# A change to a kernel

A Trainium2 kernel in Tile. Each change is traced through the code before it is run; then its result is given, and at the end why.

## The inputs

From the reference program:

~~~python
D_MODEL = 1024
BATCH = 1
SEQ = 256
DEPTH = 1
D_CONV = D_MODEL // 2
D_POOL = D_MODEL // 2
D_SC = D_MODEL // 2
CONV_A_K = 31
SC_K = 3
POOL_WINDOWS = (2, 4, 8, 16)
N_POOL_GROUPS = len(POOL_WINDOWS)
POOL_GROUP_DIM = D_POOL // N_POOL_GROUPS
POOL_OUT_DIM = D_MODEL // N_POOL_GROUPS
MAX_WINDOW = max(POOL_WINDOWS)
N_BRANCH = 3
PROJ_SPLITS = (D_CONV, 2 * D_CONV, 2 * D_CONV + D_POOL, 2 * D_CONV + D_POOL + D_SC,
               2 * D_CONV + D_POOL + 2 * D_SC, 2 * D_CONV + D_POOL + 3 * D_SC)
D_IN_PROJ = 2 * D_CONV + D_POOL + 3 * D_SC + N_BRANCH * D_MODEL
N_MEM = 256
XATTN_HEADS = 4
XATTN_HEAD_DIM = D_MODEL // XATTN_HEADS
MOE_GROUPS = 4
EXPERTS_PER_GROUP = 4
N_EXPERTS = MOE_GROUPS * EXPERTS_PER_GROUP
EXPERT_TOP_K = 2
D_EXPERT = D_MODEL // 4
EPS = 1e-6
GRID_W = 64
ATT_HEADS = 8
ATT_KV_HEADS = 2
ATT_HEAD_DIM = 64
ATT_Q_DIM = ATT_HEADS * ATT_HEAD_DIM
ATT_KV_DIM = ATT_KV_HEADS * ATT_HEAD_DIM
ATT_BLOCK = 128
ROPE_THETA = 10000.0
X_HEADS = 4
def setup_inputs(seed=0):
    out = dict(first_inputs(seed))
    for name, value in second_inputs(seed + 1).items():
        if name != "x":
            out[name + "_2"] = value
    return out
def setup_inputs(seed=0):
    import zlib
    import numpy as np
    out = dict(_drawn_inputs(seed))
    spreads = {}
    factors = {'pool_scale': 3.448,
     'norm_x_g': 8.0,
     'norm_mem_g': 3.503,
     'b_rg': 28.109,
     'b_re': 22.265,
     'q_norm_g_2': 8.0,
     'k_norm_g_2': 6.54,
     'conv_b_2': 3.912,
     'hg_lb_2': 2.778,
     'hg_out_norm_g_2': 3.006}
    for name, (base, spread) in spreads.items():
        noise = np.random.default_rng([zlib.crc32(name.encode()), seed]).standard_normal(out[name].shape)
        drawn = base * np.exp(spread * noise) if base else spread * noise
        out[name] = jnp.asarray(drawn.astype(out[name].dtype))
    for name, factor in factors.items():
        out[name] = (out[name] * factor).astype(out[name].dtype)
    return out
~~~

## The kernel

This version passes the check below. Parts that the changes do not touch are left out, as marked.

~~~python
import copy
from contextlib import ExitStack, contextmanager
import numpy as np
import concourse.bacc as bacc
import concourse.bass as bass
import concourse.tile as tile
from concourse import mybir
from concourse.bass_utils import run_bass_kernel_spmd
F32 = mybir.dt.float32
F32R = mybir.dt.float32r
U8 = mybir.dt.uint8
AF = mybir.ActivationFunctionType
# ... lines 13 to 15 left out
P = 128
T = 256
D = 1024
EPS = 1e-6
# ... lines 20 to 94 left out
VOFF = {}
# ... lines 96 to 103 left out
        self.dep = [None] * nk
# ... lines 105 to 110 left out
        self.flat = banks
# ... lines 112 to 117 left out
class Task:
    def __init__(self, gen, prio, ready):
        self.gen, self.prio, self.ready = gen, prio, ready
        self.pe, self.on, self.done, self.busy = False, None, False, False
    def at(self):
# ... lines 123 to 129 left out
class Clock:
# ... lines 131 to 148 left out
    def issue(self, eng, cost, reads, writes, lag=0.0):
# ... lines 150 to 157 left out
        for ap in reads:
# ... lines 159 to 164 left out
            else:
                l.append([lo, hi, end, False, eng])
# ... lines 167 to 172 left out
class Engine:
    BASE = (AF.Copy, AF.Identity, AF.Square)
# ... lines 175 to 192 left out
                    c.func = f
            c.issue(self.key, cost, reads, writes)
            return fn(out, *args, **kw)
        return call
class Net:
# ... lines 198 to 204 stand in the diff
        self.dbg = dbg or {}
        self.c = Clock()
        self.V = Engine(self.c, tc.nc.vector, "dve")
        self.S = Engine(self.c, tc.nc.scalar, "act")
        self.rings = {}
        pool = lambda name, bufs, **kw: ctx.enter_context(tc.tile_pool(name=name, bufs=bufs, **kw))
        self.cpool = pool("const", 1)
        self.stg = pool("stg", self.STG)
        self.wsp = pool("wsp", 4)
        self.big = pool("big", 8)
        self.sml = pool("sml", 3)
        self.ps = pool("ps", 8, space=PSUM)
        self.uid = 0
        self.tasks = []
        self.gowner, self.groups = [], []
# ... lines 220 to 225 stand in the diff
            self.pieces.append((name, nk, nc_, off))
            off += P * nk * nc_
        self.used = self.n_dma = self.n_hi = self.n_lo = 0
        self.stage, self.whi, self.wlo = {}, {}, {}
        self.kept = {"stg": self.stage, "whi": self.whi, "wlo": self.wlo}
# ... lines 231 to 234 left out
    def tile(self, pool, shape, dt, tag, bufs):
# ... lines 236 to 242 left out
        ring.append(name)
# ... lines 244 to 253 left out
    def v4(self, dt=F32):
        return self.t4(dt).rearrange("p (a t) -> p a t", a=4)
# ... lines 256 to 259 left out
    def t8(self, dt=F32):
        return self.tile(self.big, [P, 8, T], dt, "t8", 8)
    def t1(self, w=256):
        return self.tile(self.sml, [P, 256], F32, "t1", 4)[:, :w]
    def t2(self, tag="t2", bufs=2, pool=None):
        return self.tile(pool or self.sml, [P, 2, T], F32, tag, bufs)
    def col(self, w, tag="col", bufs=8):
        return self.tile(self.sml, [P, 16 if tag == "col" else 8], F32, tag, bufs)[:, :w]
    def row(self, tag, bufs=1, pool=None):
        return self.tile(pool or self.sml, [P, T], F32, tag, bufs)
    def vec(self, name, i, n=1):
        o, _ = VOFF[name]
        return self.vecs[:, o + i:o + i + n]
# ... lines 273 to 278 left out
    def spawn(self, gen, prio):
        t = Task(gen, prio, self.now)
        self.tasks.append(t)
        self.tasks.sort(key=lambda x: x.prio)
        return t
# ... lines 284 to 294 left out
    def runnable(self, t, late=False):
        at = t.at()
# ... lines 297 to 301 left out
    def wait(*ts):
        yield None, lambda: max(t.ready for t in ts) if all(t.done for t in ts) else None
    def splits(self, urgent):
        c, f = self.c, self.c.free
        for n, eng, lim, tag in ((self.n_lo, "dve", self.LO - 1, ("wlo", self.LO)),
# ... lines 307 to 312 left out
            at = max(c.when([src] + ([self.whi[n]] if eng == "dve" else [])), self.room(*tag))
# ... lines 314 to 323 left out
    def room(self, tag, bufs):
# ... lines 325 to 346 left out
    def cost(self, n):
        name, nk, nc, _ = self.pieces[n]
        return nk * nc / 1024 * (1.3 if name.startswith("w_e") else 2.7)
    def load(self, most=1 << 30):
        while self.n_dma < min(len(self.pieces), most):
            _, nk, nc, off = self.pieces[self.n_dma]
            w = nk * nc
            if len(self.ringed) < self.STG:
                s = self.tile(self.stg, [P, 1024], F32, "stg", self.STG)[:, :w]
# ... lines 356 to 364 left out
    def lend(self, n):
        self.lending = True
        for _ in range(n):
            t = self.t8().rearrange("p a t -> p (a t)")
            self.spare += [t[:, :1024], t[:, 1024:]]
        self.load()
    def reclaim(self):
        self.lending, self.spare = False, []
    def dma(self, eng, out, in_):
        eng.dma_start(out, in_)
        c = self.c
        at = c.when([], [out])
# ... lines 377 to 392 left out
    def need(self, t, until=None):
        while t is not None and not t.done and not (until and until()):
            if self.advance(t):
                continue
            f = self.c.free
            late = min(f["dve"], f["act"])
            at = [x.at() if x.pe else (x.at() if x is t else max(x.at(), late)) - self.AHEAD
                  for x in self.tasks if x.at() is not None]
            at = [x for x in at if x > self.now]
            if at:
                self.skip = min(at)
            else:
                x = next((x for x in [t] + self.tasks if x.at() is not None), None)
                if x is not None:
                    self.step(x)
                else:
                    self.force()
        self.skip = 0.0
# ... lines 411 to 416 left out
    def bank(self, n=1):
        def free():
            if len(self.live) + n > self.banks:
                return None
            ring, busy = self.rings.get((id(self.ps), "b"), []), self.busy()
            idle = sorted(self.c.used(x) for x in ring if x not in busy)
            k = n - 1 - (8 - len(ring))
            return 0.0 if k < 0 else idle[k] if k < len(idle) else None
        yield "pe", free
        bs = [self.bank_tile() for _ in range(n)]
        return bs[0] if n == 1 else bs
    def acquire(self, tag, n, most):
        yield None, lambda: 0.0 if self.held.get(tag, 0) + n <= most else None
        self.held[tag] = self.held.get(tag, 0) + n
# ... lines 431 to 441 left out
    def unbank(self, *bs):
        for b in bs:
            self.live.remove(b.tensor.name)
    def gtile(self):
        self.banks = self.BANKS
        room = lambda: len(self.busy()) <= 6
# ... lines 448 to 451 left out
    def gbanks(self, n):
        self.groups.append([[], None])
        bs = []
        for _ in range(n):
            bs.append(self.tile(self.ps, [P, 512], F32, "b", 8))
# ... lines 457 to 466 left out
    def take(self, name):
        nm, nk, ncol, _ = self.pieces[self.used]
# ... lines 469 to 478 left out
    def settle(self, aps, out):
        at = self.c.when(aps, out)
        while at > self.now + 0.1 and self.advance():
            pass
    def mm(self, out, lhsT, rhs, start, stop):
        n = size(rhs)
        slow = rhs.dtype == F32
        self.c.issue("pe", max(0.107 if slow else 0.027, 0.0022 + n * (4 if slow else 1) / 2400.0), [lhsT, rhs], [out])
        self.nc.tensor.matmul(out, lhsT, rhs, start=start, stop=stop, skip_group_check=True)
# ... lines 488 to 493 left out
        for _ in range(npc):
# ... lines 495 to 524 left out
        for _ in range(npc):
# ... lines 526 to 545 left out
    def split_hi(self, act, k, n, src):
        self.S.copy(act.hi[:, k:k + n], src)
    def split_lo(self, act, k, n, src):
        self.V.tensor_sub(act.lo[:, k:k + n], src, act.hi[:, k:k + n])
        act.mark(k, n)
    def split(self, *args):
        self.split_hi(*args)
        self.split_lo(*args)
# ... lines 554 to 557 left out
    def warm(self, func):
        self.S.activation(self.scrap, self.eps, func)
    def small(self, w):
        return self.col(w) if w <= 16 else self.t1(w) if w <= 256 else self.t2().rearrange("p a t -> p (a t)")[:, :w]
    def seed(self, ms, w, eps=None, out=None):
        s = self.small(w) if out is None else out
        self.S.activation(s, ms, AF.Abs_reciprocal_sqrt, bias=self.eps if eps is None else eps)
        return s
    def newton(self, out, ms, w, seed, eps=EPS):
        a = self.small(w)
        self.V.scalar_tensor_tensor(a, ms, eps, seed, op0=ALU.add, op1=ALU.mult)
        self.V.scalar_tensor_tensor(a, a, -0.5, seed, op0=ALU.mult, op1=ALU.mult)
        self.V.scalar_tensor_tensor(out, a, 1.5, seed, op0=ALU.add, op1=ALU.mult)
    def rsqrt(self, out, ms, w):
        self.newton(out, ms, w, self.seed(ms, w))
    class Sum:
        def __init__(self, net, tag="acc"):
            self.net, self.acc, self.tag, self.tiles, self.n = net, None, tag, [], 0
        def add(self, x, gain=None, keep=None):
# ... lines 577 to 598 left out
    def rms(self, tiles, r, rc=None):
# ... lines 600 to 614 left out
    def memory(self, mem, gname, act, r=None, rc=None):
        m, st = self.t8(), self.Sum(self, "macc")
# ... lines 617 to 629 left out
        act.dep = [t] * 8
        return (self.rms_task(st, t, None, rc, 2), self.rms_task(st, t, r, None, 6)) if r is not None else t
    def k_proj(self, name, act, g, kT, rt, r):
        ps = self.lin(name, act)
        def ev():
            yield from self.wait(rt)
# ... lines 636 to 639 left out
    def v_proj(self, name, act, g, v, rt, rc):
        ps = self.lin_tok(name, act)
        def ev():
            yield from self.wait(rt)
# ... lines 644 to 647 left out
    def softmax(self, ps, scale, nscale):
        nb, sm, rs = [self.col(2, "smx", 16) for _ in range(3)]
        self.V.tensor_reduce(nb, ps, axis=AX.X, op=ALU.max)
# ... lines 651 to 661 left out
    def scales(self, rt, rc, by):
        sc = [self.col(2, "scl", 4) for _ in range(2)]
        def gen():
            yield from self.wait(rt)
# ... lines 666 to 679 left out
    def xhead(self, h, q, kT, v, out, deps, vdep, sc):
        yield from self.wait(*deps)
# ... lines 682 to 733 left out
        self.ones128 = const("ones128", P, 1.0 / 128)
# ... lines 735 to 753 left out
        for _ in range(self.WARM):
# ... lines 755 to 777 left out
    def mixer(self, raw, rt, r, act, keys, values):
        V, S = self.V, self.S
# ... lines 780 to 782 left out
        def a_ev(g, ps):
            yield from self.wait(rt)
# ... lines 785 to 812 left out
        def conv_c():
            for b in range(4):
                yield from self.wait(*c_done[:b // 2 + 1])
# ... lines 816 to 825 left out
        def cb_ev(ps):
            yield from self.wait(cconv)
# ... lines 828 to 832 left out
        def gates(n=2):
# ... lines 834 to 838 left out
            for _ in range(n):
                ps = self.lin(w, act)
                sg = self.v4()
# ... lines 842 to 846 left out
        def c_out(g, ps):
            yield from self.wait(g2[g][1])
# ... lines 849 to 864 left out
        def pool_task():
            yield from self.wait(ud)
# ... lines 867 to 880 left out
        def p_out(g, ps, dep):
            yield from self.wait(g1[g][1], dep)
# ... lines 883 to 904 left out
        mact = self.new_act()
        def a_out(g, ps):
            yield from self.wait(g0[g][1], mdep[g])
# ... lines 908 to 920 left out
        self.drain(*[t for t in mact.dep[4:5]])
        return mact
    def conv_a(self, apad, done, aact):
        V, S = self.V, self.S
        acc = self.v4()
        for g in range(2):
            yield from self.wait(done[g])
            bs = (2 * g, 2 * g + 1)
# ... lines 929 to 937 left out
        aact.dep[0].prio = 0
# ... lines 939 to 946 left out
        st = self.Sum(self, "macc")
# ... lines 948 to 963 left out
    def residual(self, name, act, gname, turn=0):
        nxt = self.new_act() if gname else None
        st = self.Sum(self)
# ... lines 967 to 985 left out
    def rms_task(self, st, after, r, rc=None, prio=0):
        def gen():
            if after is not None:
                yield from self.wait(after)
# ... lines 990 to 995 left out
        V = self.V
        b4 = lambda t: t.to_broadcast([P, 2, 4])
        mx, oh, im = self.pc(1), self.pc(4), self.pc(1)
        V.tensor_reduce(mx, src, axis=AX.X, op=ALU.max)
        V.tensor_tensor(oh, src, b4(mx), op=ALU.is_ge)
        V.tensor_mul(oh, oh, self.idx4[:, None, :].to_broadcast([P, 2, 4]))
        V.tensor_reduce(im, oh, axis=AX.X, op=ALU.max)
        V.tensor_tensor(oh, oh, b4(im), op=ALU.is_equal)
        return mx, oh
    def route(self, rc, sel):
        V, S = self.V, self.S
        bank = yield from self.bank()
# ... lines 1008 to 1027 left out
        eg, sg = self.pc(4), self.pc(1)
# ... lines 1029 to 1043 left out
        V.tensor_reduce(rk, rm, axis=AX.X, op=ALU.add)
# ... lines 1045 to 1054 left out
        V.tensor_reduce(sg, eg, axis=AX.X, op=ALU.add)
        l2 = self.pc(4)
        V.scalar_tensor_tensor(l2, oh1, -3.0e38, ls, op0=ALU.mult, op1=ALU.add)
        _, oh2 = self.first_max(l2)
        V.tensor_add(oh1, oh1, oh2)
        V.tensor_mul(ex, ex, oh1)
        V.tensor_reduce(s2, ex, axis=AX.X, op=ALU.add)
# ... lines 1062 to 1067 left out
    def slot_scalars(self, out, bank, sels):
        n = len(sels)
        b = bank[:, :8 * n].rearrange("p (g e) -> p g e", g=n)[:, :, 0:5]
# ... lines 1071 to 1075 left out
    def expert_hidden(self, h, sc, e, ea):
        s = self.tile(self.ph[0], [P, T], F32, "hs", 2)
        self.S.activation(s, h[:, 0:T], AF.Silu, scale=sc[:, 0:1])
        self.V.scalar_tensor_tensor(s, h[:, T:2 * T], sc[:, 1 + e:2 + e], s, op0=ALU.mult, op1=ALU.mult)
# ... lines 1080 to 1086 left out
    def new_ea(self, bufs=4):
        return [self.tile(self.ph[0], [P, 2, P], F32R, "mea", bufs) for _ in range(2)]
# ... lines 1089 to 1101 left out
    def overflow(self, xh, xl, loads, room):
        V, S = self.V, self.S
        p = self.ph[0]
        ohg, rk = self.routed
        past = p.tile([P, 2, 1], F32, name="past")
# ... lines 1107 to 1115 stand in the diff
            s, hi, lo = st[:, turn[0]:turn[0] + 1024], hl[:, :1024], hl[:, 1024:]
            off = self.pieces[n][3]
            self.nc.sync.dma_start(s, self.a["wstream"][off:off + P * 1024].rearrange("(p w) -> p w", p=P))
            S.copy(hi, s)
            V.tensor_sub(lo, s, hi)
            return hi, lo
        for g in range(4):
            sel = p.tile([P, 2, P], F32R, tag="osel", name=self.name("osel"))
            selT = p.tile([P, T], F32R, tag="oselT", name=self.name("oselT"))
            for i in range(2):
                V.tensor_scalar(sel[:, i], self.iota, past[:, i], ohg[:, i, g:g + 1], op0=ALU.is_equal, op1=ALU.mult)
            b = bank()
# ... lines 1128 to 1131 left out
            self.slot_scalars(sc, bank(), [sel])
            sc = sc[:, 0, 0:5]
            for k in range(8):
                b = bank()[:, :P]
                self.gather(b, xh, xl, sel, k)
                self.gather_split(xg[:, 0, k], xg[:, 1, k], b, k)
            y = gt().flat
            for e in range(4):
                h, k = bank(), 0
                ups, downs = loads[4 * g + e]
                for n in ups:
                    hi, lo = load(n)
                    k = self.up_mm(h, xg[:, 0], xg[:, 1], [(hi[:, c * 512:(c + 1) * 512], lo[:, c * 512:(c + 1) * 512])
                                                           for c in range(2)], k)
                ea = self.new_ea(2)
                for _ in self.expert_hidden(h, sc, e, ea):
# ... lines 1148 to 1151 left out
            for half in range(2):
                cs = slice(half * 512, half * 512 + 512)
                S.copy(yt[:, 0, cs], y[half])
# ... lines 1155 to 1169 left out
        self.S.activation(hi, ps, AF.Copy, scale=g)
        self.V.scalar_tensor_tensor(lo, ps, g, hi, op0=ALU.mult, op1=ALU.subtract)
    def moe(self, st, xdone, fill):
        V, S = self.V, self.S
        p = self.ph[0]
        rc = self.col(2, "rc", 2)
        rt = self.rms_task(st, xdone[1], None, rc)
# ... lines 1177 to 1180 left out
        def xtok():
            for half in range(2):
                yield from self.wait(xdone[half])
# ... lines 1184 to 1193 left out
        def routing():
            yield from self.wait(rt)
            yield from self.route(rc, sel)
        xt, ro = self.spawn(xtok(), 1), self.spawn(routing(), 0)
        selT = p.tile([P, 4, T], F32R, name="selT")
        xgh, xgl = [p.tile([P, 8, 4 * P], F32R, name=n) for n in ("xgh", "xgl")]
        def scalars():
            yield from self.wait(ro)
            b = yield from self.bank()
            self.slot_scalars(sc, b, [sel[:, :, g] for g in range(4)])
            self.unbank(b)
        def selt():
            yield from self.wait(ro)
            for j in range(2):
                b = yield from self.bank()
# ... lines 1209 to 1214 left out
                self.unbank(b)
        def gathers(k):
            yield from self.wait(ro, xt)
            b = yield from self.bank()
# ... lines 1219 to 1221 left out
            self.unbank(b)
        gd = [self.spawn(gathers(k), 1) for k in range(8)]
        sct, sT = self.spawn(scalars(), 2), self.spawn(selt(), 3)
        self.warm(AF.Exp)
        fill()
        self.drain(ro, xt, *gd, sct, sT)
        while self.tasks:
            self.need(self.tasks[0])
        of = lambda nm, e: [i for i, x in enumerate(PLAN) if x[:2] == (nm, e)]
        loads = [(of("w_e_gu", e), of("w_e_down", e)) for e in range(16)]
# ... lines 1232 to 1238 stand in the diff
                self.overflow(xh, xl, loads, room)
        self.c.__dict__.update(clock)
        self.lend(self.LEND)
        with self.phase("moe1"):
            return self.experts(xgh, xgl, sc, selT)
    def experts(self, xgh, xgl, sc, selT):
        V, S = self.V, self.S
        self.warm(AF.Silu)
        dn = [self.bank_now().rearrange("p (a t) -> p a t", a=2) for _ in range(4)]
        def hidden(e):
# ... lines 1249 to 1251 left out
            for _ in range(4):
# ... lines 1253 to 1257 left out
            t = self.groups[-1][1] = self.spawn(self.expert_hidden(h, sc[:, g], e % 4, ea), 0)
            return ea, t
        def combine(g, y, after):
            yt = self.t8(F32R).rearrange("p a t -> p (a t)").rearrange("p (c d) -> p c d", c=2)
            for j in range(2):
                cs = slice(j * 512, j * 512 + 512)
                S.copy(yt[:, 0, cs], y[j])
                V.tensor_sub(yt[:, 1, cs], y[j], yt[:, 0, cs])
                yield
            for m in range(8):
                if m % 4 == 0:
                    yield "pe", lambda: 0.0 if after is None else after.ready if after.done else None
                for c in range(2):
                    self.mm(dn[m // 2][:, m % 2], yt[:, c, m * P:(m + 1) * P], selT[:, g],
# ... lines 1272 to 1274 left out
        for e in range(16):
            (ea, t), nxt = nxt, hidden(e + 1) if e < 15 else None
            if e == self.BACK:
# ... lines 1278 to 1293 left out
    def block1(self):
# ... lines 1295 to 1300 left out
        raw, act, st, r = self.new_act(), self.new_act(), self.Sum(self), self.row("r", 2)
# ... lines 1302 to 1308 left out
        def start():
            yield from self.wait(rt)
            late = None
            for k in range(0, 8, 2):
                h = self.t2()
                for i in range(2):
                    self.V.scalar_tensor_tensor(h[:, i], x[:, k + i], self.vec("norm_mix_g", k + i), r,
                                                op0=ALU.mult, op1=ALU.mult)
                self.split_hi(act, k, 2, h)
                if late:
                    self.split_lo(*late)
                late = act, k, 2, h
                yield
            self.split_lo(*late)
        pt = self.spawn(parts(), 1)
        raw.dep = [pt] * 8
        rt = self.rms_task(st, pt, r, None, 1)
        act.dep = [self.spawn(start(), 1)] * 8
        rm, rmc = self.row("rm"), self.col(2, "rmc", 1)
        vd, kd, mt, tl = [], [], [], []
        def keys(load):
            if load:
                tl.append(self.new_act())
# ... lines 1332 to 1334 left out
            self.spawn(self.router_gain(), 9)
            tl.extend((self.t8(), self.t8().rearrange("p a t -> p (a t)").rearrange("p (i d) -> p i d", i=2)))
            for g in range(2):
                kd.append(self.k_proj("w_xkv", tl[0], g, tl[1], mt[1], rm))
        def values():
            vd.append(self.v_proj("w_xkv", tl[0], len(vd), tl[2], mt[0], rmc))
        with self.phase("mix", t4=8, pad=2, padw=286):
            mact = self.mixer(raw, rt, r, act, keys, values)
        act, st, xd = self.residual("w_o", mact, "norm_x_g", 4)
        rc = self.col(2, "rc", 2)
        rt = self.rms_task(st, xd[1], None, rc)
        self.show("x1", x)
        with self.phase("xattn", t4=2):
            o = self.xattn("w_xq", act, rt, rc, tl[1], tl[2], kd, vd, values)
            self.drain(*o.dep)
        mem2 = self.new_act()
        self.rm2, self.rmc2 = self.row("rm"), self.col(2, "rmc", 1)
        self.mt2 = self.memory(self.a["memT_2"], "mem_norm_g_2", mem2, self.rm2, self.rmc2)
        _, st, xd = self.residual("w_xo", o, None)
# ... lines 1354 to 1359 stand in the diff
        return dn
    def between(self, dn):
        V, x = self.V, self.x
        gg = self.cpool.tile([P, 8], F32, name="gg")
        V.tensor_mul(gg, self.vec("norm_f_g", 0, 8), self.vec("pre_mix_g_2", 0, 8))
        act = self.new_act()
        st, sg = self.Sum(self), self.Sum(self, "macc")
        r, rc, rf = self.row("r", 2), self.col(2, "rc", 2), self.row("rl")
        def first():
# ... lines 1369 to 1375 left out
            for j in range(4):
                k = 2 * j
                st.add(x[:, k:k + 2])
                sg.add(x[:, k:k + 2], lambda i: self.vec("norm_f_g", k + i))
                yield
            self.warm(AF.Abs_reciprocal_sqrt)
            b, c = bs = yield from self.bank(2)
            self.mean_bc(b[:, :T], st.acc, self.ones1024)
            self.mean_bc(c[:, :T], sg.acc, self.ones1024)
            yield
            def mix(o, w):
                m = self.small(w)
                V.tensor_scalar(m, b[:, o:o + w], EPS, None, op0=ALU.mult)
                V.tensor_add(m, m, c[:, o:o + w])
                return m, self.seed(m, w, self.eps2)
            m, s = mix(0, T)
            self.mean_col(b[:, T:T + 2], st.acc)
            self.mean_col(c[:, T:T + 2], sg.acc)
            self.newton(r, m, T, s, EPS * EPS)
            self.seed(b[:, :T], T, out=rf)
            both.extend((mix(T, 2), bs))
        both = []
        def second():
            yield from self.wait(t)
            (m, s), bs = both
            self.newton(rc, m, 2, s, EPS * EPS)
            yield
            self.newton(rf, bs[0][:, :T], T, rf)
            self.unbank(*bs)
        def scale():
            yield from self.wait(t2)
            for k in range(8):
                V.scalar_tensor_tensor(x[:, k], x[:, k], self.vec("norm_f_g", k), rf, op0=ALU.mult, op1=ALU.mult)
                yield
# ... lines 1410 to 1416 stand in the diff
        flat = lambda t: t.rearrange("p a t -> p (a t)")
        lbv = self.vec("hg_lb_2", 0, 16).rearrange("p (d l b) -> p d l b", d=2, l=2)
        mx = self.col(8).rearrange("p (d b) -> p d b", d=2)
        e = self.col(16).rearrange("p (d l b) -> p d l b", d=2, l=2)
        lb = self.cpool.tile([P, 2, 4], F32, name="lb")
        lbm = self.cpool.tile([P, 2, 4], F32, name="lbm")
        def bounds():
# ... lines 1424 to 1427 left out
            V.tensor_add(lb, e[:, :, 0], e[:, :, 1])
            V.reciprocal(lb, lb)
            V.tensor_mul(lb, lb, e[:, :, 0])
            V.tensor_scalar(lbm, lb, -1.0, 1.0, op0=ALU.mult, op1=ALU.add)
            yield
        bt = self.spawn(bounds(), 3)
        p = self.ph[0]
        w = "w_in_2"
        f, kk, qq = [self.t8().rearrange("p (d a) t -> p d a t", d=2) for _ in range(3)]
        q = self.v4()
        sg = self.v4()
        vt = p.tile([P, 2, 640], F32, name="vt")
        qa, ka = self.v4(), self.row("ka", 1, p)
        def f_ev(d, ps):
            yield from self.wait(rt, bt)
            for s in self.PAIRS:
                V.tensor_mul(f[:, d, s], ps[:, s], self.bc(r, 2))
# ... lines 1445 to 1453 stand in the diff
                V.tensor_mul(dst[:, s], ps[:, s], self.bc(r, 2))
                if fin is not None:
                    S.activation(dst[:, s], dst[:, s], fin)
                yield
        sqs, deps = [], {"v": []}
        def a_ev(ps):
            for s in self.PAIRS:
                S.copy(qa[:, s], ps[:, s])
                sq = self.t2("sq", 2)
                S.activation(sq, ps[:, s], AF.Square)
                sqs.append(sq)
                yield
        deps["a"] = self.evac(a_ev(self.lin(w, act)))
        def k_ev(ps):
            yield from self.wait(rt)
            V.tensor_mul(ka, ps[:, 0], r)
            yield
# ... lines 1471 to 1477 stand in the diff
        def v_ev(g, ps):
            yield from self.wait(rct)
            for i in range(2):
                S.activation(vt[:, i, g * 320:(g + 1) * 320], ps[i][:, :320], AF.Copy, scale=rc[:, i:i + 1])
            yield
        for g in range(2):
            deps["v"].append(self.evac(v_ev(g, self.lin_tok(w, act))))
        def g_ev(ps):
            yield from self.wait(deps["k"])
            V.tensor_mul(sg[:, 3], ps[:, 0], r)
            S.activation(sg, sg, AF.Silu)
# ... lines 1489 to 1491 left out
        mact = self.mact = self.new_act()
        self.need(self.sgd)
        self.banks = self.MORE
        self.need(heads)
        for b in range(4):
            mact.dep[b] = self.pairs[b]
# ... lines 1498 to 1504 stand in the diff
    def gqa(self, qa, ka, vt, deps, sqs, rt, rc):
        V, S = self.V, self.S
        rq, rk = self.v4(), self.row("rk", 1, self.ph[0])[:, None]
        self.pairs, self.mact = [], None
        def pair(b):
            yield from self.acquire("prob", 2, 4)
            bs = yield from self.bank(2)
            sc = [x.rearrange("p (a t) -> p a t", a=2) for x in bs]
            probs = []
            for j in range(2):
                rows = slice(64 * j, 64 * j + 64)
                for i in range(2):
                    self.mm(sc[j][:, i], rq[rows, b, i * P:(i + 1) * P], rk[rows, 0], i == 0, True)
            yield
            for j in range(2):
                p = yield from self.softmax(sc[j], *[t[:, :, b, j] for t in qs])
                probs.append(p)
                self.unbank(bs[j])
                yield
            yield None, lambda: 0.0 if len(deps["v"]) == 2 else None
            yield from self.wait(*deps["v"])
            yield from self.acquire("probT", 2, 2)
            pTs = []
            for j in range(2):
                pT = yield from self.transpose_p(probs[j])
                pTs.append(pT)
                yield
            self.held["prob"] -= 2
            ob = yield from self.bank()
            o = ob[:, :T]
            for j in range(2):
                rows = slice(64 * j, 64 * j + 64)
                for m in range(2):
                    self.mm(o[rows], vt[:, m, 64 * j:64 * j + 64], pTs[j][:, m], m == 0, m == 1)
            self.held["probT"] -= 2
            yield
            S.copy(qa[:, b], o)
            self.unbank(ob)
            yield None, lambda: None if self.mact is None else 0.0
            mact = self.mact
            S.copy(mact.hi[:, b], qa[:, b])
            V.tensor_sub(mact.lo[:, b], qa[:, b], mact.hi[:, b])
            mact.mark(b)
        yield from self.wait(deps["a"], rt)
        b = yield from self.bank()
        ms = b[:, :16].rearrange("p (i b j) -> p i b j", i=2, b=4)
        for n in range(4):
            for i in range(2):
                self.mm(ms[:, i, n], sqs[n // 2][:, n % 2, i * P:(i + 1) * P], self.seg2, n == 0 and i == 0, True)
        yield
        qs = [self.col(16).rearrange("p (i b j) -> p i b j", i=2, b=4) for _ in range(2)]
        fl = [t.rearrange("p i b j -> p i (b j)") for t in qs]
        rb = rc[:, :, None].to_broadcast([P, 2, 8])
# ... lines 1558 to 1560 left out
        self.unbank(b)
        V.tensor_mul(m3, m3, rb)
        self.rsqrt(ri, m2, 16)
        V.tensor_mul(r3, r3, rb)
        V.tensor_scalar(fl[0], r3, 1.0 / 8, None, op0=ALU.mult)
        V.tensor_scalar(fl[1], r3, -1.0 / 8, None, op0=ALU.mult)
        yield
        swap = [i ^ 1 for i in range(32)]
        for n in range(0, 4, 2):
            x, y = qa[:, n:n + 2], rq[:, n:n + 2]
            sw = self.t2()
            V.stream_shuffle(sw, x, swap)
            V.scalar_tensor_tensor(y, x, self.vec("q_norm_g_2", 0), self.bc(self.cos, 2), op0=ALU.mult, op1=ALU.mult)
            V.scalar_tensor_tensor(sw, sw, self.vec("q_norm_sw", 0), self.bc(self.sin, 2), op0=ALU.mult, op1=ALU.mult)
            V.tensor_add(y, y, sw)
            yield
        yield from self.wait(deps["k"])
        sq = self.t2("sq", 2)[:, 0]
        S.activation(sq, ka, AF.Square)
        b = yield from self.bank()
        self.mm(b[:, :T], self.seg64, sq, True, True)
        yield
        rr = self.t1()
        self.rsqrt(rr, b[:, :T], T)
        self.unbank(b)
        V.scalar_tensor_tensor(ka, ka, self.vec("k_norm_g_2", 0), rr, op0=ALU.mult, op1=ALU.mult)
        sw = self.t1()
        V.stream_shuffle(sw, ka, swap)
# ... lines 1589 to 1595 stand in the diff
        yield from self.wait(*deps["f"], deps["q"])
        fl = [flat(f[:, d]) for d in range(2)]
        kf, kb = flat(kk[:, 0]), flat(kk[:, 1])
        qb, qf = flat(qq[:, 0]), flat(qq[:, 1])
        at = self.t8().rearrange("p (i n) t -> p i n t", i=2)
        V.tensor_mul(qf, flat(q), fl[0])
        V.tensor_mul(qb, flat(q), fl[1])
# ... lines 1603 to 1612 left out
        def prod(lhs, rhs):
            b = yield from self.bank()
# ... lines 1615 to 1619 left out
        for i in range(2):
            b, bt = yield from prod(lambda n: ds(xs, n, i), lambda n: ds(flat(q), n, i))
            yield
            S.copy(at[:, i, :, i * P:(i + 1) * P], bt)
            self.unbank(b)
# ... lines 1625 to 1633 left out
        for n_, h in enumerate(LEVELS):
# ... lines 1635 to 1641 left out
            for i in range(2):
                b = yield from prod(lambda n: xs[:, n * T + i * P:n * T + (i + 1) * P], lambda n: mixed(n, i, h))
                banks.append(b)
# ... lines 1645 to 1653 left out
            for i in range(2):
                dst, (b, bt) = at[:, i, :, i * P:(i + 1) * P], banks[i]
# ... lines 1656 to 1661 left out
                self.unbank(b)
            yield
        for si in range(2):
            kx, qx = ((kf, qf), (kb, qb))[si]
            b, bt = yield from prod(lambda n: ds(kx, n, si), lambda n: ds(qx, n, 1 - si))
            yield
            S.copy(at[:, si, :, (1 - si) * P:(2 - si) * P], bt)
# ... lines 1669 to 1696 stand in the diff
        if end:
            self.warm(AF.Abs_reciprocal_sqrt)
        for k, b in banks:
            st.add(b, keep="acc" if k == 6 else "sq" if k == 4 and len(banks) == 2 else None)
            yield
            for i in range(2):
                if end:
                    V.tensor_scalar(y[:, k + i], b[:, i], self.vec(gname, k + i), None, op0=ALU.mult)
                else:
                    S.activation(y[:, k + i], b[:, i], AF.Copy, scale=self.vec(gname, k + i))
            yield
    def lin_post(self, name, act, gname, gnext, fill=None, col=False, together=False):
        y, st = self.t8(), self.Sum(self, "macc")
        both = self.lin_both(name, act, 2) if together else None
        for g in range(2):
            ps = next(both) if together else self.lin(name, act)
            t = self.evac(self.squared(st, y, [(4 * g + 2 * j, ps[:, 2 * j:2 * j + 2]) for j in range(2)], gname))
        return self.post(y, st, t, gnext, fill, col)
    def post(self, y, st, after, gnext, fill=None, col=False):
        V, x = self.V, self.x
        nxt = self.new_act() if gnext else None
        sx = self.Sum(self)
        r = self.row("rl")
# ... lines 1720 to 1726 stand in the diff
                for s in ss:
                    V.tensor_add(x[:, s], x[:, s], y[:, s])
                    for k in range(s.start, s.stop):
                        if gnext:
                            self.split_gain(nxt, x, self.vec(gnext, k), k)
# ... lines 1732 to 1734 left out
            if gnext:
                for k in range(0, 8, 2):
                    sx.add(x[:, k:k + 2])
# ... lines 1738 to 1740 left out
        ft = self.spawn(fin(), 0)
        if not gnext:
            self.need(ft)
            return None
        nxt.dep = [ft] * 8
        if col:
            rc = self.col(2, "rc", 2)
            return nxt, self.rms_task(sx, ft, None, rc), rc
# ... lines 1749 to 1769 left out
    def ffn(self, act, rt, r):
        V, S = self.V, self.S
        def hidden(i, ps, ea):
            yield from self.wait(rt)
# ... lines 1774 to 1777 left out
            for s in self.PAIRS:
                V.tensor_mul(u[:, s, 1:257], ps[:, s], self.bc(r, 2))
                for m in (s.start, s.start + 1):
                    S.activation(c[:, m], u[:, m, 0:T], AF.Identity, scale=self.vec("conv_w_2", col(m) * 3),
                                 bias=self.vec("conv_b_2", col(m)))
                yield
            for m in range(4):
                for j in (1, 2):
                    V.scalar_tensor_tensor(c[:, m], u[:, m, j:j + T], self.vec("conv_w_2", col(m) * 3 + j), c[:, m],
                                           op0=ALU.mult, op1=ALU.add)
# ... lines 1788 to 1791 left out
            self.split(ea, 0, 2, c[:, 0:2])
# ... lines 1793 to 1799 left out
        for i in range(0, 22, 2):
            if i < 18:
                ahead.append(group(i + 4))
            ea = ahead.pop(0)
            if dn is None:
                self.need(ea.dep[0])
                dn = [self.bank_now().rearrange("p (a t) -> p a t", a=2) for _ in range(4)]
            self.down(dn, "w_down_2", ea, i == 0, i == 20)
        y, st = self.t8(), self.Sum(self, "macc")
        def ev():
            yield from self.squared(st, y, [(2 * j, dn[j]) for j in range(4)], "post_ffn_g_2")
            self.live = []
        return y, st, self.spawn(ev(), 0)
    def block2(self, dn, out):
        self.out = out
        act, rt, rct, r, rc = self.between(dn)
        vd = []
        def fill():
            vd.append(self.v_proj("w_xkv_2", mem2, len(vd), v, self.mt2[0], self.rmc2))
# ... lines 1819 to 1825 stand in the diff
            act, rt, rc = self.lin_post("w_out_2", mact, "post_mix_g_2", "pre_x_g_2", fill, col=True,
                                       together=True)
        self.show("x5", self.x)
        with self.phase("xattn2", t4=2):
            o = self.xattn("w_xq_2", act, rt, rc, self.kT2, v, self.kd2, vd, fill)
            self.drain(*o.dep)
        act, rt, r = self.lin_post("w_xo_2", o, "post_x_g_2", "pre_ffn_g_2")
        self.show("x6", self.x)
        with self.phase("ffn", t4=2, pad=2, padw=258):
            y, st, t = self.ffn(act, rt, r)
        self.post(y, st, t, None)
# ... lines 1837 to 1843 left out
def constants():
# ... lines 1845 to 1850 left out
    pair = (np.arange(P) % 64) // 2
    sign = np.where(np.arange(P) % 2 == 0, -1.0, 1.0)
    c[:, 128:384] = np.cos(ang)[:, pair].T
    c[:, 384:640] = (np.sin(ang)[:, pair] * sign).T
# ... lines 1855 to 1905 left out
def kernel(**inputs):
    arrays = layout(inputs)
    nc = bacc.Bacc("TRN2", target_bir_lowering=False, num_devices=1)
    aps = {k: nc.dram_tensor(k, a.shape, mybir.dt.from_np(a.dtype), kind="ExternalInput").ap()
# ... lines 1910 to 1916 left out
~~~

## The check

Each version is built for the chip and then run in the instruction-level simulator with its race detector on. The run must end, and the outputs must be finite and agree with the reference within bounds. A version can fail by a data race, a semaphore race, a deadlock, NaN or inf, wrong values, a read of memory that it has not written, or a refusal by the build. The simulator fills memory that was never written with NaN and refuses most reads of bytes that still belong to an earlier tile. Tile gives a tile its slot at its first write; tiles of one tag take their slots in the order in which the code first writes them, while other ready work may be reordered; a deadlock over slots is found when the kernel is built.

## Change 1, to the kernel above

~~~diff
--- before.py
+++ after.py
@@ -198,7 +198,7 @@
     BANKS, MORE = 4, 6
     HI, LO, STG = 4, 3, 6
     AHEAD = 1.5
-    LEND, BACK = 3, 14
+    EARLY, LEND, BACK = 2, 2, 14
     MARGIN = 2.0
     def __init__(self, ctx, tc, aps, dbg=None):
         self.ctx, self.tc, self.nc, self.a = ctx, tc, tc.nc, aps
@@ -220,6 +220,7 @@
         self.banks = self.BANKS
         self.skip = 0.0
         self.live, self.held = [], {}
+        self.scaled = None
         self.pieces, off = [], 0
         for name, _, rows, cols in PLAN:
             nk, nc_ = len(rows) // P, len(cols)
@@ -1107,9 +1108,9 @@
         V.tensor_scalar(past, rk, float(-P), None, op0=ALU.add)
         bank = lambda: self.ps.tile([P, 512], F32, tag="b", name=self.name("b_"))
         gt = lambda: Group([bank() for _ in range(2)])
-        st, hl, xg, yt = [t.rearrange("p a t -> p (a t)") for t in room]
+        st, hl, xg = [t.rearrange("p a t -> p (a t)") for t in room]
+        yt = xg.rearrange("p (c d) -> p c d", c=2)
         xg = xg.rearrange("p (c k t) -> p c k t", c=2, k=8)
-        yt = yt.rearrange("p (c d) -> p c d", c=2)
         turn = [0]
         def load(n):
             turn[0] ^= 1024
@@ -1232,7 +1233,7 @@
         ET = mybir.EngineType
         most = self.nc.values_load(self.most[0:1, 0:1], engines=[ET.PE, ET.Activation, ET.DVE, ET.SP],
                                    min_val=0, max_val=T)
-        room = [self.t8()] + [self.t8(F32R) for _ in range(3)]
+        room = [self.t8()] + [self.t8(F32R) for _ in range(2)]
         clock = copy.deepcopy(self.c.__dict__)
         with self.phase("ovf"):
             with self.tc.If(most > P):
@@ -1354,6 +1355,7 @@
         self.show("x2", x)
         self.kT2 = self.t8()
         def fill2():
+            self.lend(self.EARLY)
             self.kd2 = [self.k_proj("w_xkv_2", mem2, g, self.kT2, self.mt2[1], self.rm2) for g in range(2)]
         with self.phase("moe"):
             dn = self.moe(st, xd, fill2)
@@ -1410,7 +1412,7 @@
         t = self.spawn(first(), 0)
         t2 = self.spawn(second(), 1)
         act.dep = [t] * 8
-        self.xt = self.spawn(scale(), 8)
+        self.scale = scale
         return act, t, t2, r, rc
     def mixer2(self, act, rt, rct, r, rc):
         V, S = self.V, self.S
@@ -1445,9 +1447,9 @@
                 S.activation(f[:, d, s], f[:, d, s], AF.Sigmoid)
                 yield
             for b in range(4):
-                V.tensor_scalar(f[:, d, b], f[:, d, b], lbm[:, d, b:b + 1], lb[:, d, b:b + 1],
-                                op0=ALU.mult, op1=ALU.add)
-            yield
+                S.activation(f[:, d, b], f[:, d, b], AF.Identity, scale=lbm[:, d, b:b + 1], bias=lb[:, d, b:b + 1])
+                if b % 2:
+                    yield
             S.activation(flat(kk[:, d]), flat(f[:, d]), AF.Identity, scale=-1.0, bias=1.0)
         def mul_r(dst, ps, fin=None):
             for s in self.PAIRS:
@@ -1471,7 +1473,7 @@
             V.tensor_mul(sg[:, 0], ps[:, 1], r)
             V.tensor_mul(sg[:, 1:3], ps[:, 2:4], self.bc(r, 2))
         deps["k"] = self.evac(k_ev(self.lin(w, act)))
-        heads = self.spawn(self.gqa(qa, ka, vt, deps, sqs, rct, rc), 2)
+        heads = self.spawn(self.gqa(qa, ka, vt, deps, sqs, rct, rc), 0)
         deps["f"] = [self.evac(f_ev(d, self.lin(w, act))) for d in range(2)]
         deps["q"] = self.evac(mul_r(q, self.lin(w, act), AF.Silu))
         deps["hg"] = hg = self.spawn(self.hgrn(f, kk, qq, q, vt, sg, deps), 1)
@@ -1498,7 +1500,7 @@
             mact.dep[4 + b] = hg
         self.need(hg)
         for b in range(4):
-            mact.dep[4 + b] = self.tails[b // 2]
+            mact.dep[4 + b] = self.tails[0]
         while any(t in self.tasks for t in self.pairs):
             self.need(next(t for t in self.pairs if t in self.tasks))
         return mact
@@ -1589,7 +1591,7 @@
         V.tensor_mul(rk[:, 0], ka, self.cos)
         V.tensor_mul(sw, sw, self.sin)
         V.tensor_add(rk[:, 0], rk[:, 0], sw)
-        self.pairs = [self.spawn(pair(b), 2) for b in range(4)]
+        self.pairs = [self.spawn(pair(b), 1) for b in range(4)]
     def hgrn(self, f, kk, qq, q, vt, sg, deps):
         V, S = self.V, self.S
         flat = lambda t: t.rearrange("p a t -> p (a t)")
@@ -1669,28 +1671,44 @@
             self.unbank(b)
         yield None, lambda: None if self.mact is None else 0.0
         mact = self.mact
-        def tail(n):
-            bb = yield from self.bank()
-            b = bb.rearrange("p (a t) -> p a t", a=2)
-            for j in range(2):
-                for i in range(2):
-                    self.mm(b[:, j], vt[:, i, 128 + (n + j) * P:128 + (n + j + 1) * P], at[:, i, n + j],
-                            j == 0 and i == 0, i == 1)
-            yield
-            sq, buf = self.t2("sq", 2), self.v4()
-            o, rr = buf[:, 0:2], buf[:, 2:4]
-            S.activation(sq, b, AF.Square)
-            V.tensor_mul(o, b, sg[:, n:n + 2])
-            self.unbank(bb)
-            mb = yield from self.bank()
-            self.mm(mb, self.ones128, flat(sq), True, True)
-            yield
-            self.rsqrt(flat(rr), mb, 512)
-            self.unbank(mb)
-            V.scalar_tensor_tensor(o, o, self.vec("hg_out_norm_g_2", 0), rr, op0=ALU.mult, op1=ALU.mult)
-            self.split(mact, 4 + n, 2, o)
+        def tails():
+            bs, sqs, os, rs = [], [], [], []
+            for n in (0, 2):
+                bb = yield from self.bank()
+                b = bb.rearrange("p (a t) -> p a t", a=2)
+                for j in range(2):
+                    for i in range(2):
+                        self.mm(b[:, j], vt[:, i, 128 + (n + j) * P:128 + (n + j + 1) * P], at[:, i, n + j],
+                                j == 0 and i == 0, i == 1)
+                bs.append(bb)
+            yield
+            self.warm(AF.Abs_reciprocal_sqrt)
+            for n, bb in zip((0, 2), bs):
+                b = bb.rearrange("p (a t) -> p a t", a=2)
+                sq, buf = self.t2("sq", 2), self.v4()
+                S.activation(sq, b, AF.Square)
+                V.tensor_mul(buf[:, 0:2], b, sg[:, n:n + 2])
+                self.unbank(bb)
+                sqs.append(sq)
+                os.append(buf[:, 0:2])
+                rs.append(flat(buf[:, 2:4]))
+            mbs = yield from self.bank(2)
+            for sq, mb in zip(sqs, mbs):
+                self.mm(mb, self.ones128, flat(sq), True, True)
+            yield
+            seeds = [self.seed(mb, 512) for mb in mbs]
+            for n, o, rr, mb, s in zip((0, 2), os, rs, mbs, seeds):
+                self.newton(rr, mb, 512, s)
+                self.unbank(mb)
+                V.scalar_tensor_tensor(o, o, self.vec("hg_out_norm_g_2", 0), rr.rearrange("p (a t) -> p a t", a=2),
+                                       op0=ALU.mult, op1=ALU.mult)
+                self.split_hi(mact, 4 + n, 2, o)
+                if n:
+                    yield
+                    self.split_lo(mact, 4, 2, os[0])
+            self.split_lo(mact, 6, 2, os[1])
         yield from self.wait(*deps["v"], self.sgd)
-        self.tails = [self.spawn(tail(n), 1) for n in (0, 2)]
+        self.tails = [self.spawn(tails(), 1)]
     def squared(self, st, y, banks, gname):
         V, S = self.V, self.S
         end = banks[-1][0] == 6
@@ -1720,7 +1738,7 @@
         self.need(after, lambda: st.n == 4)
         rt = self.rms_task(st, None, r)
         def fin():
-            yield from self.wait(rt, after)
+            yield from self.wait(rt, after, *([self.scaled] if self.scaled else []))
             for ss in ((slice(0, 1), slice(1, 2)), (slice(2, 4),), (slice(4, 6),), (slice(6, 8),)):
                 for s in ss:
                     V.tensor_mul(y[:, s], y[:, s], self.bc(r, s.stop - s.start))
@@ -1819,7 +1837,7 @@
         with self.phase("mix2", t4=6):
             mact = self.mixer2(act, rt, rct, r, rc)
             self.show("x4", self.x)
-            self.need(self.xt)
+            self.scaled = self.spawn(self.scale(), 8)
             mem2 = self.new_act()
             self.memory(self.a["memT_2"], "mem_norm_g_2", mem2)
             v = self.t8().rearrange("p a t -> p (a t)").rearrange("p (i d) -> p i d", i=2)
~~~

### Trace

Step 1. The hunks.
- Constants: `EARLY` = 2 is new and `LEND` goes from 3 to 2.
- `self.scaled = None` is initialised.
- `overflow`: `room` unpacks three tiles, and `yt` becomes a second view of the `xg` tile.
- `moe`: `room` takes 3 tiles of tag "t8" instead of 4.
- `fill2`: `self.lend(self.EARLY)` takes 2 tiles of tag "t8" early.
- `between`: `scale` is stored and no longer spawned.
- `f_ev`: the affine on `f` moves from VectorE to ScalarE, with a yield every second `b`.
- `gqa` and `pair` get new priorities.
- `hgrn`: two `tail(n)` tasks become one `tails()`. It touches tags "sq", the v4 tag, "t2" and PSUM tag "b".
- `mact.dep[4 + b]` points to `tails[0]`.
- `fin` in `post` also waits for `self.scaled`, which `block2` spawns after `mixer2`.

Step 2. `overflow` aliasing. Can `yt` overwrite `xg` while it is still read? `yt` is written at `S.copy(yt[:, 0, cs], y[half])`, after the loop `for e in range(4)` has issued every `self.up_mm(h, xg[:, 0], xg[:, 1], ...)`. The next `g` rewrites `xg` through `gather_split`. Both views belong to one tile, so the write-after-read pairs are tracked on that tile. Sizes agree: 2 × 1024 = 2 × 8 × 128 = 2048 elements, and all are F32R. No fault appears here.

Step 3. The "t8" count, limit 8. At `room`, `kT2` is 1, the lent tiles 2, `room` 3, and `xh`, `xl` apparently 2, which gives 8. `mem2` is last used by `k_proj` in `fill2`. The allocation of `xh` and `xl` is left out, so this total is not proved, but it does not exceed the limit on the printed lines. In `experts` the lent tiles are 4 where they were 3, while the `room` tiles and `xh`, `xl` are no longer used.

Step 4. `f_ev`. `S.activation(f[:, d, b], ..., AF.Identity, scale=lbm[:, d, b:b + 1], bias=lb[:, d, b:b + 1])` uses two per-partition operands. The Trainium skill gives an ACTIVATE as func(scale * in + bias), with scale and bias as immediates or `[128,1]` pointers, so the form is legal. `lb` and `lbm` are written in `bounds`, and `yield from self.wait(rt, bt)` precedes the reads. The arithmetic is the same f·lbm + lb.

Step 5. The moved `scale`. Does anything read `x` before it is scaled? The next change to `x` is `V.tensor_add(x[:, s], x[:, s], y[:, s])` in `fin`, which now waits for `self.scaled`. `rf` has tag "rl" with one slot, and `post` takes `r = self.row("rl")`. If `scale` were traced after the first write of `r`, that write would need the release of `rf`. The reads in `scale` depend on `x` and `rf`, not on `r`. The waits are closed by `yield from self.wait(t2)` and the new term in `fin`.

Step 6. Banks in `tails`. It holds one bank while it asks for a second, then releases both before `self.bank(2)`. A `pair` takes two banks and frees each after its softmax without asking for another in the printed lines. `self.banks = self.MORE` gives 6. A circular hold is not visible. `sq` takes both of its 2 slots, and each is read by `self.mm(mb, self.ones128, flat(sq), True, True)`, which needs no third "sq" tile. The v4 tag has 6 slots in phase "mix2". `q`, `sg`, `qa`, `rq` and two `buf` make 6 even if `q` is still held. Tiles in left-out lines of `hgrn` are not counted.

Step 7. Temporaries of the two reciprocal square roots. The lines are:
`seeds = [self.seed(mb, 512) for mb in mbs]`, then in a loop `self.newton(rr, mb, 512, s)`.
`seed` calls `self.small(w)` with w = 512. Since 512 > 256, `small` returns `self.t2().rearrange(...)`. The defaults of `t2` are `tag="t2", bufs=2`, pool `sml`.
Run by hand:
- `seed(mbs[0])`: tile s0, written by ScalarE, slot 1 of 2.
- `seed(mbs[1])`: tile s1, written by ScalarE, slot 2 of 2.
- `newton(rr0, mbs[0], 512, s0)`: `a = self.small(512)` is a third "t2" tile, a0. Its first write is `scalar_tensor_tensor(a, ms, eps, seed)`, which needs a slot.

Step 8. Can a slot become free before that write? s0 is read by all three instructions of this `newton`. The third reads `a` and `seed`, so it cannot precede the write of a0, and s0 is held until after it. s1 is read by the second trip's `newton`, whose first instruction writes a1, another "t2" tile. Tiles of one tag are first written in code order, so a1 comes after a0, and a1 also lacks a slot. Hence a0 waits for s0 or s1, s0 waits for a0, and s1 waits for a1, which waits behind a0. Moving other ready work forward does not help, because every release needs an instruction in this cycle.

Step 9. Is the count really 2, given `pool("sml", 3)`? The body of `Net.tile` is partly left out, but each call carries its own count: "t1" asks for 4 and "col" for 8 from the same pool of 3, so the argument is meant as the tag's count. The removed code fits exactly: `self.rsqrt(flat(rr), mb, 512)` takes one seed and one `a`, two tiles, and finishes before another can be taken in that task. `newton` of `m` in `between` uses width 256 or 2, hence "t1" or "col", and does not reach "t2". The PSUM operand `mb` has one PSUM input per instruction, so legality is not an issue.

Step 10. The remaining lines of `tails`: `split_hi` and `split_lo` mark chunks 4 to 7 of `mact`, and `mact.dep` for 4 to 7 is the one task. The order of hi before lo is kept for both halves.

Step 11. Ranking. The slot cycle on tag "t2" is met on every schedule, because `seeds` always holds both slots before either `newton` starts. The "t8" total and the "rl" row are possible concerns only. The forecast is that the build finds the cycle over slots and reports a deadlock. The remaining doubt is the left-out body of `Net.tile`.

Verdict before the run: it deadlocks (chance of passing: 5 in 100).

### Result

The version deadlocked.

~~~text
DeadlockException: Deadlock detected!
Tile t21300_8407 (needed by I-8408, InstTensorScalarPtr from kernel.py::195) is waiting for a slot of tag 't2' of pool 'sml' (bufs=2); all of that tag's slots are held by t21298_8403, t21299_8405.
Tile stg1306_8491 (needed by I-8492, InstDMACopy from kernel.py::375) is waiting for a slot of tag 'stg' of pool 'stg' (bufs=6); all of that tag's slots are held by stg1195_7895, stg1198_7913, stg1202_7936, stg1207_7959, stg1287_8343, stg1295_8397.
If the tiles on a line above must be live at the same time, raise bufs= for their tag or give some of them another tag.
  line 1930, in kernel: with tile.TileContext(nc) as tc:
~~~

## Trying a fix

Steps 7 and 8 found it: t21298_8403 and t21299_8405 are the two seeds, t21300_8407 is the first `a` of `newton`, and bufs=2 leaves it no slot. The 'stg' line is likely a consequence. The seeds need storage outside "t2"; `rs` already exists.

~~~diff
--- before.py
+++ after.py
@@ -1697,5 +1697,5 @@
                 self.mm(mb, self.ones128, flat(sq), True, True)
             yield
-            seeds = [self.seed(mb, 512) for mb in mbs]
+            seeds = [self.seed(mb, 512, out=rr) for mb, rr in zip(mbs, rs)]
             for n, o, rr, mb, s in zip((0, 2), os, rs, mbs, seeds):
                 self.newton(rr, mb, 512, s)
~~~

Each seed now lands in its own half of a v4 tile, and only `a` takes "t2", one per `newton`, dead when that call ends. The last instruction updates `rr` in place elementwise, as `between` does with `rf`. No tile is added. The remaining risk is a fault hidden so far: the "t8" total, the six v4 slots, or the "rl" row under the moved `scale`. The printed counts fit, so a pass is likely. Chance of passing: 82 in 100.

The patched version passed the check.

The run confirms that moving the seeds out of "t2" ends the deadlock; the patched version was not run on a chip. The patch cures the fault for the check, by freeing storage, and adds no tile. Both seeds are still taken before either `newton`, so the batching of the change stays. Interleaving each seed with its `newton` would likely mend it too. The other hunks were not tested alone.

## Why change 1 failed

The deciding rule is Tile's: first writes of one tag keep code order, and a slot returns only after the last use of its tile. Here each of the two releases needed an instruction ordered after the write that was waiting. Before the change, `self.rsqrt(flat(rr), mb, 512)` took one seed and one `a` with no yield between, so two slots were enough.

On a chip. The build stops while the instructions are being ordered, so no program exists and nothing reaches a chip.

The trace in hindsight. The forecast of the trace was right, and steps 7 and 8 decided it.

Step 10 is false in "`split_hi` and `split_lo` mark chunks 4 to 7": only `split_lo` calls `act.mark(k, n)`, here with (4, 2) and (6, 2).

Step 9 inferred the tag's count from the calls, since `Net.tile` is partly left out; the message's `bufs=2` settles it. Step 3 guessed 2 tiles for `xh` and `xl`, and step 6 left hidden `hgrn` tiles uncounted. The "t8" and "rl" lines are unchanged in the patched version, which passes, so they do not stop the check.

To carry over. When calls that each take and finish with temporaries are batched into all-seeds-then-all-refinements, count the tag's tiles live at once, including the extra one each refinement takes, against its `bufs`, and check whether any release can happen without the blocked write.
